# A change to a kernel

A Trainium2 kernel in Tile. Each change is traced through the code before it is run; then its result is given, and at the end why.

## The reference

~~~python
import jax, jax.numpy as jnp
from jax import lax
import numpy as np
D_MODEL = 1024
BATCH = 1
SEQ = 2048
DEPTH = 1
GRID_W = 64
HEAD_DIM = 64
A_HEADS = D_MODEL // (2 * HEAD_DIM)
A_KV_HEADS = A_HEADS // 4
A_WINDOW = 128
A_BLOCK = 128
B_HEADS = D_MODEL // (2 * HEAD_DIM)
B_KH_MAX = 8
B_KW = 16
D_FF = 4 * D_MODEL
EPS = 1e-6
A_WIDTH = A_HEADS * HEAD_DIM
A_KV_WIDTH = A_KV_HEADS * HEAD_DIM
B_WIDTH = B_HEADS * HEAD_DIM
IN_WIDTH = A_WIDTH + 2 * A_KV_WIDTH + 3 * B_WIDTH + 2 * D_MODEL
kernel_name = "hybrid_window_gqa_natten_gated_encoder"
def rms_norm(x, g):
    xf = x.astype(jnp.float32)
    var = jnp.mean(xf * xf, axis=-1, keepdims=True)
    return (xf * lax.rsqrt(var + EPS)).astype(x.dtype) * g
def alibi_slopes(n):
    return 2.0 ** (-8.0 * jnp.arange(1, n + 1, dtype=jnp.float32) / n)
def windowed_gqa(q, k, v, sink):
    b, s, _, d = q.shape
    nb = s // A_BLOCK
    grp = A_HEADS // A_KV_HEADS
    qb = q.reshape(b, nb, A_BLOCK, A_KV_HEADS, grp, d)
    pad = ((0, 0), (A_BLOCK, A_BLOCK), (0, 0), (0, 0))
    kp = jnp.pad(k, pad)
    vp = jnp.pad(v, pad)
    slopes = alibi_slopes(A_HEADS).reshape(A_KV_HEADS, grp)
    sink_f = sink.astype(jnp.float32).reshape(A_KV_HEADS, grp)
    scale = d ** -0.5
    def block(i):
        qi = qb[:, i]
        ki = lax.dynamic_slice_in_dim(kp, i * A_BLOCK, 3 * A_BLOCK, axis=1)
        vi = lax.dynamic_slice_in_dim(vp, i * A_BLOCK, 3 * A_BLOCK, axis=1)
        q_pos = i * A_BLOCK + jnp.arange(A_BLOCK)
        k_pos = (i - 1) * A_BLOCK + jnp.arange(3 * A_BLOCK)
        dist = jnp.abs(q_pos[:, None] - k_pos[None, :])
        valid = (dist <= A_WINDOW) & (k_pos[None, :] >= 0) & (k_pos[None, :] < s)
        sc = jnp.einsum('bqkgd,bskd->bkgqs', qi, ki).astype(jnp.float32) * scale
        sc = sc - slopes[:, :, None, None] * dist.astype(jnp.float32)
        sc = jnp.where(valid, sc, -jnp.inf)
        sink_col = jnp.broadcast_to(sink_f[None, :, :, None, None], sc.shape[:-1] + (1,))
        p = jax.nn.softmax(jnp.concatenate([sc, sink_col], axis=-1), axis=-1)[..., :-1]
        return jnp.einsum('bkgqs,bskd->bqkgd', p.astype(v.dtype), vi)
    out = lax.map(block, jnp.arange(nb))
    return jnp.moveaxis(out, 0, 1).reshape(b, s, A_WIDTH)
def neighborhood_attn(q, k, v, rpb):
    b, s, h, d = q.shape
    rows = s // GRID_W
    kh = min(B_KH_MAX, rows)
    qg = q.reshape(b, rows, GRID_W, h, d)
    kg = k.reshape(b, rows, GRID_W, h, d)
    vg = v.reshape(b, rows, GRID_W, h, d)
    cols = jnp.arange(GRID_W)
    col_start = jnp.clip(cols - B_KW // 2, 0, GRID_W - B_KW)
    col_idx = col_start[:, None] + jnp.arange(B_KW)[None, :]
    dc = col_idx - cols[:, None] + (B_KW - 1)
    rpb_f = rpb.astype(jnp.float32)
    scale = d ** -0.5
    def row(r):
        r0 = jnp.clip(r - kh // 2, 0, rows - kh)
        kr = lax.dynamic_slice_in_dim(kg, r0, kh, axis=1)
        vr = lax.dynamic_slice_in_dim(vg, r0, kh, axis=1)
        kn = kr[:, :, col_idx]
        vn = vr[:, :, col_idx]
        qr = lax.dynamic_index_in_dim(qg, r, axis=1, keepdims=False)
        sc = jnp.einsum('bchd,brckhd->bhcrk', qr, kn).astype(jnp.float32) * scale
        dr = r0 + jnp.arange(kh) - r + (B_KH_MAX - 1)
        bias = rpb_f[:, dr[:, None, None], dc[None, :, :]]
        sc = sc + jnp.transpose(bias, (0, 2, 1, 3))[None]
        p = jax.nn.softmax(sc.reshape(b, h, GRID_W, kh * B_KW), axis=-1)
        p = p.reshape(b, h, GRID_W, kh, B_KW).astype(v.dtype)
        return jnp.einsum('bhcrk,brckhd->bchd', p, vn)
    out = lax.map(row, jnp.arange(rows))
    return jnp.moveaxis(out, 0, 1).reshape(b, s, B_WIDTH)
def setup_inputs(seed: int = 0) -> dict:
    key = jax.random.key(seed)
    ks = jax.random.split(key, 14)
    f32 = jnp.float32
    def nrm(k, shape, scale):
        return jax.random.normal(k, shape, f32) * scale
    return {
        "x": nrm(ks[0], (BATCH, SEQ, D_MODEL), 1.0),
        "norm_mix": 1.0 + nrm(ks[1], (DEPTH, D_MODEL), 0.02),
        "w_in": nrm(ks[2], (DEPTH, D_MODEL, IN_WIDTH), D_MODEL ** -0.5),
        "b_gate": nrm(ks[3], (DEPTH, 2 * D_MODEL), 0.01),
        "sink": nrm(ks[4], (DEPTH, A_HEADS), 0.5),
        "rpb": nrm(ks[5], (DEPTH, B_HEADS, 2 * B_KH_MAX - 1, 2 * B_KW - 1), 0.1),
        "w_proj_a": nrm(ks[6], (DEPTH, A_WIDTH, D_MODEL), A_WIDTH ** -0.5),
        "w_proj_b": nrm(ks[7], (DEPTH, B_WIDTH, D_MODEL), B_WIDTH ** -0.5),
        "w_out": nrm(ks[8], (DEPTH, D_MODEL, D_MODEL), D_MODEL ** -0.5),
        "norm_mlp": 1.0 + nrm(ks[9], (DEPTH, D_MODEL), 0.02),
        "w_up": nrm(ks[10], (DEPTH, D_MODEL, D_FF), D_MODEL ** -0.5),
        "w_down": nrm(ks[11], (DEPTH, D_FF, D_MODEL), D_FF ** -0.5),
        "norm_final": 1.0 + nrm(ks[12], (D_MODEL,), 0.02),
    }
def reference(x, norm_mix, w_in, b_gate, sink, rpb, w_proj_a, w_proj_b, w_out,
              norm_mlp, w_up, w_down, norm_final):
    b, s, _ = x.shape
    sizes = [A_WIDTH, A_KV_WIDTH, A_KV_WIDTH, B_WIDTH, B_WIDTH, B_WIDTH, D_MODEL, D_MODEL]
    offsets = [int(o) for o in np.cumsum(sizes)[:-1]]
    for l in range(DEPTH):
        h = rms_norm(x, norm_mix[l])
        z = h @ w_in[l]
        q_a, k_a, v_a, q_b, k_b, v_b, g_a, g_b = jnp.split(z, offsets, axis=-1)
        y_a = windowed_gqa(q_a.reshape(b, s, A_HEADS, HEAD_DIM),
                           k_a.reshape(b, s, A_KV_HEADS, HEAD_DIM),
                           v_a.reshape(b, s, A_KV_HEADS, HEAD_DIM), sink[l])
        y_b = neighborhood_attn(q_b.reshape(b, s, B_HEADS, HEAD_DIM),
                                k_b.reshape(b, s, B_HEADS, HEAD_DIM),
                                v_b.reshape(b, s, B_HEADS, HEAD_DIM), rpb[l])
        gates = jax.nn.sigmoid((jnp.concatenate([g_a, g_b], axis=-1) + b_gate[l])
                               .astype(jnp.float32)).astype(x.dtype)
        merged = (gates[..., :D_MODEL] * (y_a @ w_proj_a[l])
                  + gates[..., D_MODEL:] * (y_b @ w_proj_b[l]))
        x = x + merged @ w_out[l]
        h2 = rms_norm(x, norm_mlp[l])
        x = x + jnp.square(jax.nn.relu(h2 @ w_up[l])) @ w_down[l]
    return rms_norm(x, norm_final)
_drawn_inputs = setup_inputs
def setup_inputs(seed=0):
    import zlib
    import numpy as np
    out = dict(_drawn_inputs(seed))
    spreads = {}
    factors = {'norm_mix': 8.0,
     'b_gate': 39.19,
     'sink': 8.0,
     'rpb': 6.998,
     'norm_mlp': 9.203,
     'norm_final': 8.252}
    for name, (base, spread) in spreads.items():
        noise = np.random.default_rng([zlib.crc32(name.encode()), seed]).standard_normal(out[name].shape)
        drawn = base * np.exp(spread * noise) if base else spread * noise
        out[name] = __import__('jax').numpy.asarray(drawn.astype(out[name].dtype))
    for name, factor in factors.items():
        out[name] = (out[name] * factor).astype(out[name].dtype)
    return out
~~~

## The kernel

This version passes the check below. Parts that the changes do not touch are left out, as marked.

~~~python
# ... lines 1 to 4 stand in the diff
from concourse.masks import make_identity
from concourse._compat import with_exitstack
F32 = mybir.dt.float32
F32R = mybir.dt.float32r
AF = mybir.ActivationFunctionType
ALU = mybir.AluOpType
PSUM = bass.MemoryType.PSUM
DRAM = bass.MemoryType.DRAM
D = 1024
S = 2048
HD = 64
AH = 8
BH = 8
FF = 4096
EPS = 1e-6
P = 128
KC = D // P
NB = 4
BT = 512
ROWS = 32
GW = 64
NEG = -1.0e30
O_QA, O_KA, O_VA, O_QB, O_KB, O_VB, O_GA, O_GB = 0, 512, 640, 768, 1280, 1792, 2304, 3328
B_R0 = [0, 4, 12, 20]
B_NR = [12, 16, 16, 12]
B_C0 = [0, 8, 24, 40]
B_W = [24, 32, 32, 24]
B_USE = [(0, 1), (0, 2), (0, 2), (1, 2), (1, 2), (2, 2), (2, 2), (3, 1)]
T_ROWS = 26
T_RO = 12
T_COFF = [8, 8, 8, 15]
T_W = [24, 32, 32, 24]
JT = [0, 1, 1, 2]
IT = [0, 1, 1, 2]
def bias_layout():
    off, at = {}, 0
    start = []
    for j in (0, 1, 3):
        start.append(at)
        for i in (0, 1, 3):
            off[(JT[j], IT[i])] = at - start[-1]
            at += B_NR[i] * B_W[j]
        start.append(at)
    return off, start, at
def host_constants():
    import numpy as np
# ... lines 51 to 54 left out
    off, start, total = bias_layout()
    mb = np.zeros((128, total), np.float32)
    at = 0
    for j in (0, 1, 3):
        for i in (0, 1, 3):
# ... lines 60 to 62 left out
            kc = B_C0[j] + np.arange(B_W[j])
            rs = np.clip(r - 4, 0, ROWS - 8)
            cs = np.clip(c - 8, 0, GW - 16)
            okr = (kr[None] >= rs[:, None]) & (kr[None] < rs[:, None] + 8)
            okc = (kc[None] >= cs[:, None]) & (kc[None] < cs[:, None] + 16)
            ok = okr[:, None, :, None] & okc[None, :, None, :]
            n = B_NR[i] * B_W[j]
            mb[:, at : at + n] = np.where(ok.reshape(128, n), np.float32(0), np.float32(NEG))
            at += n
    return da, mb
@with_exitstack
def encoder_layer(ctx, tc, x, norm_mix, w_in, b_gate, sink, rpb, w_pa, w_pb, w_out,
                  norm_mlp, w_up, w_down, norm_final, dist_a, mask_b, out):
    nc = tc.nc
    V, A, G, PE, SY = nc.vector, nc.scalar, nc.gpsimd, nc.tensor, nc.sync
    def pool(name, side=None, space=None, stack=None):
        kw = {"reuse_waits": "tile"} if space is not DRAM else {}
        if side:
            kw["side"] = side
        if space:
            kw["space"] = space
        return (stack or ctx).enter_context(tc.tile_pool(name=name, bufs=1, **kw))
    cp = pool("cp", side="left")
    wp = pool("wp", side="right")
    dp = pool("dp", space=DRAM)
    pp = pool("pp", space=PSUM)
    n_ps = [0]
    def psum(tag, bufs):
        n_ps[0] += 1
        return pp.tile([P, 512], F32, tag=tag, bufs=bufs, name=f"{tag}_{n_ps[0]}")
    n_t = [0]
    def T(pl, shape, dt, tag, bufs):
        n_t[0] += 1
        return pl.tile(shape, dt, tag=tag, bufs=bufs, name=f"{tag}_{n_t[0]}")
    ident = cp.tile([P, P], F32, name="ident")
    make_identity(nc, ident)
    g_mix = cp.tile([P, KC], F32, name="g_mix")
# ... lines 100 to 107 stand in the diff
    def bcast(ap1d, n):
        return bass.AP(ap1d.tensor, ap1d.offset, [[0, P], [1, n]])
    qs_a = [dp.tile([2, P, S], F32, name=f"qs_a{t}") for t in range(4)]
    qs_b = [dp.tile([2, P, S], F32, name=f"qs_b{t}") for t in range(4)]
# ... lines 112 to 118 stand in the diff
    x2d = [dp.tile([BT, D], F32, name=f"x2d{b}") for b in range(NB)]
    tabs = [dp.tile([BH, T_ROWS * w], F32, name=f"tab{n}") for n, w in enumerate((24, 32, 24))]
    pending = []
    def put(dst, src):
        pending.append((dst, src))
    def flush(keep=0):
        while len(pending) > keep:
            A.dma_start(*pending.pop(0))
# ... lines 127 to 139 stand in the diff
        return w[:, c : c + n]
    def mm3(ps, lh, ll, rh, rl, first, last):
        PE.matmul(ps, lh, rh, start=first, stop=False)
        PE.matmul(ps, lh, rl, start=False, stop=False)
        PE.matmul(ps, ll, rh, start=False, stop=last)
    def feature_tile(ps, hl, pages):
        hi, lo = pages
# ... lines 147 to 179 stand in the diff
                                   op0=ALU.mult, op1=ALU.subtract)
    def pages_of(pl, tag, bufs):
        return ([T(pl, [P, 4, BT], F32R, tag, bufs) for _ in range(2)],
                [T(pl, [P, 4, BT], F32R, tag, bufs) for _ in range(2)])
    s_h1 = ExitStack()
    s_h0 = ExitStack()
    s_x = ExitStack()
# ... lines 187 to 207 stand in the diff
            feature_tile(ps, hl, hp[b])
            th = T(wp, [P, BT], F32, "z", 2)
            tl = T(pl, [P, BT], F32, "el", 2)
            if tiled:
                pv = ps.rearrange("p (r j c) -> p j r c", r=8, j=4)
                hv, lv, hr, lr = (flipped(t) for t in (th, tl, th.bitcast(F32R), tl.bitcast(F32R)))
                A.copy(hr, pv)
                V.tensor_tensor(out=lr, in0=pv, in1=hv, op=ALU.subtract)
            else:
                A.activation(th.bitcast(F32R), ps, AF.Copy, scale=scale)
                V.scalar_tensor_tensor(out=tl.bitcast(F32R), in0=ps, scalar=scale, in1=th,
                                       op0=ALU.mult, op1=ALU.subtract)
            flush()
            for e in range(2):
                for z, t in enumerate((th, tl)):
                    put(dst[e, z * 64 : z * 64 + 64, b * BT : (b + 1) * BT], t[e * 64 : e * 64 + 64, :])
            yield
    def v_tile(pl, col, dst):
        hl = slice_of([(cols(w_in[0], col), KC)])
        yield
        for b in range(NB):
            ps = psum("mm", 3)
            feature_tile(ps, hl, hp[b])
            vt = T(wp, [P, BT], F32, "z", 2)
            A.copy(vt, ps)
            p2 = psum("mm", 3)
            for t in range(4):
                PE.transpose(p2[:, t * P : (t + 1) * P], vt[:, t * P : (t + 1) * P], ident)
            flush()
            v2 = T(pl, [P, 4, 2, 2, 64], F32, "v2", 1)
            p2v = p2.rearrange("p (t e d) -> p t e d", t=4, e=2)
            A.copy(v2[:, :, :, 0].bitcast(F32R), p2v)
            V.tensor_tensor(out=v2[:, :, :, 1].bitcast(F32R), in0=p2v, in1=v2[:, :, :, 0], op=ALU.subtract)
            put(dst[b * BT : (b + 1) * BT].rearrange("(t p) e d -> p t (e d)", p=P),
# ... lines 242 to 248 stand in the diff
        if b + 1 < NB:
            make_h(b + 1)
        for f in first:
            next(f, None)
    for f in first:
        next(f, None)
    flush()
    s_x.close()
    s_a = ExitStack()
    ap_ = pool("ap", side="left", stack=s_a)
    rp = rpb[0]
    for n, (w, lo_rel) in enumerate(((24, -8), (32, -8), (24, -15))):
        tb = T(ap_, [BH, T_ROWS, w], F32, "v2", 1)
        G.memset(tb, 0.0)
        ncol = min(w, 15 - lo_rel + 1)
        first = 15 + lo_rel
        SY.dma_start(tb[:, T_RO - 7 : T_RO + 8, 0:ncol], rp[:, :, first : first + ncol])
        SY.dma_start(tabs[n], tb.rearrange("h r w -> h (r w)"))
    dist = T(ap_, [P, 384], F32, "dist", 1)
    SY.dma_start(dist, dist_a)
    bias_a = [None] * 2
    def make_bias_a(g):
        t = T(ap_, [P, 4, 384], F32, "biasa", 1)
# ... lines 272 to 277 stand in the diff
        n = hi - lo
        base = (i - 1) * P
        q = T(ap_, [P, 4, P], F32R, "qa", 2)
        for t in range(2):
            SY.dma_start(q[:, 2 * t : 2 * t + 2, :].bitcast(F32),
                         qs_a[2 * g + t][:, :, i * P : (i + 1) * P].rearrange("e p t -> p e t"))
        ka = T(ap_, [P, 2, 384], F32R, "ka", 2)
        SY.dma_start(ka[:, 0, lo:hi].bitcast(F32), ks_a[g, :, base + lo : base + hi])
        SY.dma_start(ka[0:64, 1, lo:hi].bitcast(F32), ks_a[g, 64:128, base + lo : base + hi])
        SY.dma_start(ka[64:128, 1, lo:hi].bitcast(F32), ks_a[g, 0:64, base + lo : base + hi])
        v = T(ap_, [P, 3, P], F32R, "va", 3)
        SY.dma_start(v[:, c0:c1, :].bitcast(F32),
                     vs_a[base + lo : base + hi, g, :].rearrange("(c p) d -> p c d", p=P))
        s = T(ap_, [P, 4, 384], F32, "sa", 3)
        st = T(ap_, [P, 5, 4], F32, "sta", 4)
        mx, nm, sm, es, ri = (st[:, k, :] for k in range(5))
        for h in range(4):
            ps = psum("s", 2)
            PE.matmul(ps[:, :n], q[:, h, :], ka[:, 0, lo:hi], start=True, stop=False)
            PE.matmul(ps[:, :n], q[:, h, :], ka[:, 1, lo:hi], start=False, stop=True)
            V.tensor_tensor_reduce(out=s[:, h, lo:hi], in0=ps[:, :n], in1=bias_a[g][:, h, lo:hi], scale=1.0,
                                   scalar=sink_t[:, 4 * g + h : 4 * g + h + 1], op0=ALU.add, op1=ALU.max,
                                   accum_out=mx[:, h : h + 1])
        V.tensor_scalar(nm, mx, -1.0, None, ALU.mult)
        V.tensor_tensor(out=es, in0=sink_t[:, 4 * g : 4 * g + 4], in1=nm, op=ALU.add)
        A.activation(es, es, AF.Exp)
        for h in range(4):
            A.activation(s[:, h, lo:hi], s[:, h, lo:hi], AF.Exp, bias=nm[:, h : h + 1], accum_out=sm[:, h : h + 1])
        V.tensor_tensor(out=sm, in0=sm, in1=es, op=ALU.add)
        V.reciprocal(ri, sm)
        for h in range(4):
            G.tensor_scalar(s[:, h, lo:hi], s[:, h, lo:hi], ri[:, h : h + 1], 1.0, ALU.mult, ALU.mult)
        yield
        po = psum("av", 1)
        for c in range(c0, c1):
            pt = psum("pt", 2)
            for h in range(4):
                PE.transpose(pt[:, h * P : (h + 1) * P], s[:, h, c * P : (c + 1) * P], ident)
            ph = T(ap_, [P, 512], F32R, "ph", 3)
            pl = T(ap_, [P, 512], F32R, "pl", 3)
# ... lines 318 to 324 stand in the diff
        flush()
        put(y_a[g].rearrange("(h d) t -> d h t", d=64)[:, :, i * P : (i + 1) * P],
            t.rearrange("d (h q) -> d h q", h=4))
    def chain(gens):
        now = None
        for g in gens:
            next(g)
            if now is not None:
# ... lines 333 to 367 stand in the diff
        for b in blocks:
            ps = psum("mm", 3)
            feature_tile(ps, hl, hp[b])
            z = T(wp, [P, BT], F32, "z", 2)
# ... lines 372 to 381 stand in the diff
    boff, bstart, btotal = bias_layout()
    masks = T(bp, [P, btotal], F32, "masks", 1)
    SY.dma_start(masks, mask_b)
    jstart = {0: bstart[0], 1: bstart[2], 2: bstart[4]}
    jlen = {0: bstart[1] - bstart[0], 1: bstart[3] - bstart[2], 2: bstart[5] - bstart[4]}
    def make_bias_b(h, jt):
        j = (0, 1, 3)[jt]
        w = B_W[j]
        t = T(bp, [P, 1280], F32, "biasb", 2)
        for i in (0, 1, 3):
            n = B_NR[i] * w
            o = boff[(jt, IT[i])]
            first = h * T_ROWS * w + (B_R0[i] - 8 * i - 7 + T_RO) * w + (B_C0[j] - 16 * j - 15 + T_COFF[j])
            src = bass.AP(tabs[jt].tensor, tabs[jt].offset + first, [[w, 8], [1, 16], [1, n]])
            SY.dma_start(t[:, o : o + n], src)
        G.tensor_tensor(out=t[:, : jlen[jt]], in0=t[:, : jlen[jt]],
                        in1=masks[:, jstart[jt] : jstart[jt] + jlen[jt]], op=ALU.add)
        return t
    def load_k(h):
        k = T(bp, [P, S], F32R, "kb", 2)
        SY.dma_start(k.bitcast(F32), ks_b[h // 2][h % 2])
        return k
    def attn_b(h, j, k, bias):
        e, t = h % 2, h // 2
        w, jt = B_W[j], JT[j]
        kp = 4 * w
        q = T(bp, [P, 2, 4, P], F32R, "qb", 3)
        qv = qs_b[t][e].rearrange("p (i j t) -> p i j t", i=4, j=4)[:, :, j, :]
        SY.dma_start(q[:, 0].bitcast(F32), qv)
        SY.dma_start(q[0:64, 1].bitcast(F32), qv[64:128])
# ... lines 412 to 421 stand in the diff
        s = []
        for i in range(4):
            n = B_NR[i] * w
            ps = psum("s", 2)
            for z in range(2):
                PE.matmul(ps[:, :n], q[:, z, i, :], kv[:, B_R0[i] : B_R0[i] + B_NR[i], B_C0[j] : B_C0[j] + w],
                          start=z == 0, stop=z == 1)
            o = boff[(jt, IT[i])]
            si = T(bp, [P, 512], F32, "sb", 10)
            V.tensor_tensor_reduce(out=si[:, :n], in0=ps[:, :n], in1=bias[:, o : o + n], scale=1.0, scalar=-3.0e38,
                                   op0=ALU.add, op1=ALU.max, accum_out=mx[:, i : i + 1])
            s.append(si)
        V.tensor_scalar(nm, mx, -1.0, None, ALU.mult)
        for i in range(4):
            n = B_NR[i] * w
            A.activation(s[i][:, :n], s[i][:, :n], AF.Exp, bias=nm[:, i : i + 1], accum_out=sm[:, i : i + 1])
        V.reciprocal(ri, sm)
        for i in range(4):
            n = B_NR[i] * w
            G.tensor_scalar(s[i][:, :n], s[i][:, :n], ri[:, i : i + 1], 1.0, ALU.mult, ALU.mult)
        yield
        flush()
        po = psum("av", 1)
        first = True
        for pair in range(4):
            pt = psum("pt", 2)
            at, pieces = 0, []
            for c in (2 * pair, 2 * pair + 1):
                i0, ni = B_USE[c]
                for i in range(i0, i0 + ni):
                    rr = (4 * c - B_R0[i]) * w
                    PE.transpose(pt[:kp, at + (i - i0) * P : at + (i - i0 + 1) * P], s[i][:, rr : rr + kp], ident)
                pieces.append((c, i0, ni, at))
                at += ni * P
            ph = T(bp, [P, 512], F32R, "phb", 3)
            pl = T(bp, [P, 512], F32R, "plb", 3)
            A.copy(ph[:kp, :at], pt[:kp, :at])
            V.tensor_tensor(out=pl[:kp, :at], in0=pt[:kp, :at], in1=ph[:kp, :at].bitcast(F32), op=ALU.subtract)
            if pair == 0:
# ... lines 461 to 470 stand in the diff
        put(y_b[t].rearrange("(e d) (i j t) -> e d i j t", e=2, i=4, j=4)[e, :, :, j, :],
            y.rearrange("d (i t) -> d i t", i=4))
    def all_b():
        for h in range(BH):
            k = load_k(h)
            for j in range(4):
                if j != 2:
                    bias = make_bias_b(h, JT[j])
                u = attn_b(h, j, k, bias)
                next(u)
                yield u
    def ahead_of(units, n):
        ready = []
        for u in units:
            ready.append(u)
            if len(ready) > n:
# ... lines 487 to 502 stand in the diff
    pwo = pool("pwo", side="left", stack=s_wo)
    wo = []
    def load_wo(n):
        raw = T(wp, [P, KC, P], F32, "raw", 2)
        rv = raw.rearrange("p k f -> p (k f)")
        SY.dma_start(rv, w_out[0][n * P : (n + 1) * P, :])
        hl = T(pwo, [P, 2, D], F32R, "wo", 8)
        A.copy(hl[:, 0], rv)
        V.tensor_tensor(out=hl[:, 1], in0=rv, in1=hl[:, 0].bitcast(F32), op=ALU.subtract)
        wo.append(hl)
# ... lines 513 to 534 stand in the diff
            hl = slice_of([(cols(w_pa[0], f * P), 4), (cols(w_pb[0], f * P), 4)])
            parts = []
            for n in range(2):
                ps = psum("mm" if n == 0 else "s", 3 if n == 0 else 2)
                for c in range(4):
                    mm3(ps, hl[:, 0, 4 * n + c, :], hl[:, 1, 4 * n + c, :], yh[n][:, c], yl[n][:, c], c == 0, c == 3)
                g = T(wp if n else p4, [P, BT], F32, "z", 2)
                SY.dma_start(g, zg[b][0][n, f * P : (f + 1) * P, :])
                A.activation(g, g, AF.Sigmoid, bias=bg[:, 8 * n + f : 8 * n + f + 1])
                V.tensor_tensor(out=g, in0=ps, in1=g, op=ALU.mult)
                parts.append(g)
            G.tensor_tensor(out=parts[0], in0=parts[0], in1=parts[1], op=ALU.add)
            A.copy(mh[:, f], parts[0])
            V.tensor_tensor(out=ml[:, f], in0=parts[0], in1=mh[:, f].bitcast(F32), op=ALU.subtract)
# ... lines 549 to 591 stand in the diff
    old = None
    for m in range(2):
        acc = []
        for grp in range(NG):
            last = grp == NG - 1
            ats, wds = [], []
            if last and m == 0:
                nxt = x2_tiles(mp, "xin", 8, 2)
                normalised(mp, nxt)
            for f in range(grp * GF, (grp + 1) * GF):
# ... lines 602 to 610 stand in the diff
                    r = T(wp, [P, BT], F32, "z", 2)
                    A.activation(r, ps, AF.Relu)
                    V.tensor_tensor(out=r, in0=r, in1=r, op=ALU.mult)
                    A.copy(at[:, 0, b * BT : (b + 1) * BT], r)
                    G.tensor_tensor(out=at[:, 1, b * BT : (b + 1) * BT], in0=r,
                                    in1=at[:, 0, b * BT : (b + 1) * BT].bitcast(F32), op=ALU.subtract)
                ats.append(at)
                wds.append(wd)
# ... lines 619 to 625 stand in the diff
                    if b == 3:
# ... lines 627 to 633 stand in the diff
                    for n in range(GF):
# ... lines 635 to 641 stand in the diff
        "norm_mlp", "w_up", "w_down", "norm_final"]
_OUTS = [((1, 2048, 1024), "float32")]
def kernel(**inputs):
    import numpy as _np
    import concourse.bacc as _bacc
    import concourse.tile as _tile
    from concourse import mybir as _mybir
    from concourse.bass_utils import run_bass_kernel_spmd as _run
    nc = _bacc.Bacc("TRN2", target_bir_lowering=False, num_devices=1, dynamic_dma_scratch_size=1024)
    arrays, args = {}, []
    named = [(n, _np.ascontiguousarray(inputs[n])) for n in _INS]
    named += list(zip(("dist_a", "mask_b"), host_constants()))
    for name, a in named:
        arrays[f"in_{name}_dram"] = a
        args.append(nc.dram_tensor(f"in_{name}_dram", a.shape, _mybir.dt.from_np(a.dtype), kind="ExternalInput").ap())
    for i, (shape, dtype) in enumerate(_OUTS):
        dt = _mybir.dt.from_np(_np.dtype(dtype))
        args.append(nc.dram_tensor(f"out_{i}_dram", shape, dt, kind="ExternalOutput").ap())
    with _tile.TileContext(nc, schedule_with_timeline_sim=True) as tc:
        encoder_layer(tc, *args)
    r = _run(nc, [arrays], core_ids=[0])
    got = tuple(r.results[0][f"out_{i}_dram"] for i in range(len(_OUTS)))
    return got[0]
~~~

## The check

Each version is built for the chip and then run in the instruction-level simulator with its race detector on. The run must end, and the outputs must be finite and agree with the reference within bounds. A version can fail by a data race, a semaphore race, a deadlock, NaN or inf, wrong values, a read of memory that it has not written, or a refusal by the build. The simulator fills memory that was never written with NaN and refuses most reads of bytes that still belong to an earlier tile. Tile gives a tile its slot at its first write; tiles of one tag take their slots in the order in which the code first writes them, while other ready work may be reordered; a deadlock over slots is found when the kernel is built.

## Change 1, to the kernel above

~~~diff
--- before.py
+++ after.py
@@ -1,4 +1,4 @@
-from contextlib import ExitStack
+from contextlib import ExitStack, nullcontext
 import concourse.bass as bass
 import concourse.tile as tile
 from concourse import mybir
@@ -100,8 +100,11 @@
     g_mlp = cp.tile([P, KC], F32, name="g_mlp")
     bg = cp.tile([P, 16], F32, name="bg")
     sink_t = cp.tile([P, AH], F32, name="sink_t")
-    half = cp.tile([P, 1], F32, name="half")
-    G.memset(half, -0.5)
+    power = cp.tile([P, 1], F32, name="power")
+    G.memset(power, -0.5)
+    warm = cp.tile([P, 1], F32, name="warm")
+    G.memset(warm, 1.0)
+    A.activation(warm, warm, AF.Square)
     def flipped(t):
         (step, n), _ = t.ap
         return bass.AP(t.tensor, t.offset + P - 1, [[step, n], [P, 4], [-16, 8], [-1, 16]])
@@ -112,7 +115,7 @@
     ks_a = dp.tile([2, P, S], F32, name="ks_a")
     ks_b = [dp.tile([2, P, S], F32, name=f"ks_b{t}") for t in range(4)]
     vs_a = dp.tile([S, 2, P], F32, name="vs_a")
-    vs_b = [dp.tile([S, 2, P], F32, name=f"vs_b{t}") for t in range(4)]
+    vs_b = dp.tile([S, BH, P], F32, name="vs_b")
     zg = [[dp.tile([2, D, BT], F32, name=f"zg{b}")] for b in range(NB)]
     y_a = [dp.tile([256, S], F32, name=f"y_a{g}") for g in range(2)]
     y_b = [dp.tile([P, S], F32, name=f"y_b{t}") for t in range(4)]
@@ -127,13 +130,13 @@
     def split_weights(raw, hl):
         A.copy(hl[:, 0], raw)
         G.tensor_tensor(out=hl[:, 1], in0=raw, in1=hl[:, 0].bitcast(F32), op=ALU.subtract)
-    def slice_of(parts):
+    def slice_of(parts, pl=wp):
         raw = T(wp, [P, KC, P], F32, "raw", 2)
         at = 0
         for ap, n in parts:
             SY.dma_start(raw[:, at : at + n, :], ap.rearrange("(k p) f -> p k f", p=P))
             at += n
-        hl = T(wp, [P, 2, KC, P], F32R, "whl", 2)
+        hl = T(pl, [P, 2, KC, P], F32R, "whl", 2 if pl is wp else 1)
         split_weights(raw, hl)
         return hl
     def cols(w, c, n=P):
@@ -147,33 +150,29 @@
         for k in range(KC):
             mm3(ps, hl[:, 0, k, :], hl[:, 1, k, :], hi[k // 4][:, k % 4, :], lo[k // 4][:, k % 4, :],
                 k == 0, k == KC - 1)
+    last_dma = [None]
     def load_tile(pl, tag, bufs, rows):
-        halves = []
+        t = T(pl, [P, D], F32, tag, bufs)
+        last_dma[0] = SY.dma_start(t, rows).ins
+        return t
+    def rstd_of(pl, t):
+        st = T(pl, [P, 4], F32, "st", 4)
+        junk = T(pl, [P, 512], F32, "junk", 1)
         for n in range(2):
-            t = T(pl, [P, BT], F32, tag, bufs)
-            SY.dma_start(t, rows[:, n * BT : (n + 1) * BT])
-            halves.append(t)
-        return halves
-    def rstd_of(pl, halves):
-        st = T(pl, [P, 4], F32, "st", 4)
-        for n, t in enumerate(halves):
-            junk = T(pl, [P, BT], F32, "junk", 1)
-            A.activation(junk, t, AF.Square, accum_out=st[:, n : n + 1])
-        G.tensor_tensor(out=st[:, 2:3], in0=st[:, 0:1], in1=st[:, 1:2], op=ALU.add)
-        G.tensor_scalar(st[:, 2:3], st[:, 2:3], 1.0 / D, EPS, ALU.mult, ALU.add)
-        G.tensor_tensor(out=st[:, 3:4], in0=st[:, 2:3], in1=half, op=ALU.pow)
-        return st[:, 3:4]
+            A.activation(junk, t[:, n * 512 : (n + 1) * 512], AF.Square, accum_out=st[:, n : n + 1])
+        r = st[:, 2 : 3]
+        V.scalar_tensor_tensor(out=r, in0=st[:, 0:1], scalar=D * EPS, in1=st[:, 1:2], op0=ALU.add, op1=ALU.add)
+        G.tensor_tensor(out=r, in0=r, in1=power, op=ALU.pow)
+        return r
     def normalised(pl, tiles):
-        for halves in tiles:
-            r = rstd_of(pl, halves)
-            for t in halves:
-                V.tensor_scalar(t, t, r, None, ALU.mult)
-    def transposed(tiles, gain, pages, tag, bufs):
+        for t in tiles:
+            V.tensor_scalar(t, t, rstd_of(pl, t), float(D) ** 0.5, ALU.mult, ALU.mult)
+    def transposed(tiles, gain, pages, banks):
         hi, lo = pages
         for k in range(KC):
-            ps = psum(tag, bufs)
+            ps = psum(*banks[k % len(banks)])
             for t in range(4):
-                PE.transpose(ps[:, t * P : (t + 1) * P], tiles[t][k // 4][:, (k % 4) * P : (k % 4 + 1) * P], ident)
+                PE.transpose(ps[:, t * P : (t + 1) * P], tiles[t][:, k * P : (k + 1) * P], ident)
             h, l = hi[k // 4][:, k % 4, :], lo[k // 4][:, k % 4, :]
             A.activation(h, ps, AF.Copy, scale=gain[:, k : k + 1])
             V.scalar_tensor_tensor(out=l, in0=ps, scalar=gain[:, k : k + 1], in1=h.bitcast(F32),
@@ -187,21 +186,22 @@
     h1 = pool("h1", side="left", stack=s_h1)
     h0 = pool("h0", side="left", stack=s_h0)
     xp = pool("xp", side="left", stack=s_x)
-    with nc.allow_non_contiguous_dma(reason="small per-feature vectors"):
-        A.dma_start(g_mix, norm_mix[0].rearrange("(k p) -> p k", p=P))
-        A.dma_start(g_mlp, norm_mlp[0].rearrange("(k p) -> p k", p=P))
-        A.dma_start(bg, b_gate[0].rearrange("(k p) -> p k", p=P))
-    A.dma_start(sink_t, bcast(sink[0], AH))
     xf = x[0]
     hp = []
     def make_h(b):
         pg = pages_of(h1 if b else h0, "hT", 12 if b else 4)
-        tiles = [load_tile(xp, "xin", 16, xf[b * BT + t * P : b * BT + (t + 1) * P]) for t in range(4)]
+        tiles = [load_tile(xp, "xin", 8, xf[b * BT + t * P : b * BT + (t + 1) * P]) for t in range(4)]
+        if b == 0:
+            with tc.issue_after(last_dma[0]), nc.allow_non_contiguous_dma(reason="small per-feature vectors"):
+                SY.dma_start(g_mix, norm_mix[0].rearrange("(k p) -> p k", p=P))
+                SY.dma_start(g_mlp, norm_mlp[0].rearrange("(k p) -> p k", p=P))
+                SY.dma_start(bg, b_gate[0].rearrange("(k p) -> p k", p=P))
+                SY.dma_start(sink_t, bcast(sink[0], AH))
         normalised(xp, tiles)
-        transposed(tiles, g_mix, pg, "pt", 2)
+        transposed(tiles, g_mix, pg, (("pt", 2), ("s", 2), ("pt", 2), ("s", 2), ("av", 1)))
         hp.append(pg)
-    def qk_tile(pl, col, dst, scale, tiled=False):
-        hl = slice_of([(cols(w_in[0], col), KC)])
+    def qk_tile(pl, col, dst, scale, tiled=False, whl=wp):
+        hl = slice_of([(cols(w_in[0], col), KC)], whl)
         yield
         for b in range(NB):
             ps = psum("mm", 3)
@@ -242,7 +242,7 @@
                 v2.rearrange("p t e z d -> p t (e z d)"))
             yield
     make_h(0)
-    first = [qk_tile(xp, O_KA, ks_a, 1.0), v_tile(xp, O_VA, vs_a)]
+    first = [qk_tile(xp, O_KA, ks_a, 1.0), v_tile(xp, O_VA, vs_a), qk_tile(xp, O_QA, qs_a[0], 0.125, whl=xp)]
     for f in first:
         next(f)
     for b in range(NB):
@@ -272,6 +272,7 @@
         for h in range(4):
             G.tensor_scalar(t[:, h], dist, 2.0 ** -(4 * g + h + 1), 1.0, ALU.mult, ALU.mult)
         bias_a[g] = t
+    done = []
     def attn_a(g, i):
         c0, c1 = (1 if i == 0 else 0), (2 if i == 15 else 3)
         lo, hi = c0 * P, c1 * P
@@ -318,7 +319,8 @@
             A.copy(ph, pt)
             V.tensor_tensor(out=pl, in0=pt, in1=ph.bitcast(F32), op=ALU.subtract)
             PE.matmul(po, v[:, c, :], ph, start=c == c0, stop=False)
-            PE.matmul(po, v[:, c, :], pl, start=False, stop=c == c1 - 1)
+            last = PE.matmul(po, v[:, c, :], pl, start=False, stop=c == c1 - 1).ins
+        done.append(last)
         t = T(ap_, [64, 512], F32, "ya", 2)
         A.copy(t, po[64:128, :])
         V.tensor_tensor(out=t, in0=po[0:64, :], in1=t, op=ALU.add)
@@ -333,35 +335,42 @@
                 yield from now
             now = g
         yield from now
-    def drive(units, filler, share, ahead=1):
+    def drive(units, ahead=1):
         live = []
-        for n, u in enumerate(units):
+        for u in units:
             next(u)
             live.append(u)
             if len(live) > ahead:
                 next(live.pop(0), None)
-            for _ in range(share(n)):
-                next(filler, None)
         for u in live:
             next(u, None)
+    def paced(filler, total, rest, lag):
+        for n in range(total):
+            at = n * 32 // (total - rest) - lag if n < total - rest else 31
+            with tc.issue_after(done[at]) if at >= 0 else nullcontext():
+                next(filler, None)
+        for _ in filler:
+            pass
+        del done[:]
     def all_a():
         for g in range(2):
             make_bias_a(g)
             for i in range(16):
                 yield attn_a(g, i)
     flush()
-    for _ in chain([qk_tile(ap_, O_QA, qs_a[0], 0.125), qk_tile(ap_, O_QA + P, qs_a[1], 0.125)]):
+    for _ in chain([qk_tile(ap_, O_QA + P, qs_a[1], 0.125)]):
         pass
     flush()
     dense = [qk_tile(ap_, O_QA + 2 * P, qs_a[2], 0.125), qk_tile(ap_, O_QA + 3 * P, qs_a[3], 0.125)]
     for t in range(4):
         dense.append(qk_tile(ap_, O_QB + t * P, qs_b[t], 1.0, tiled=True))
         dense.append(qk_tile(ap_, O_KB + t * P, ks_b[t], 0.125))
-        dense.append(v_tile(ap_, O_VB + t * P, vs_b[t]))
     fill = chain(dense)
-    drive(all_a(), fill, lambda n: 2 if n % 4 != 3 else 1)
-    for _ in fill:
-        pass
+    drive(all_a())
+    last_a = done[-1]
+    paced(fill, 36, 0, 3)
+    flush()
+    s_a.close()
     def gate_tile(f, blocks):
         hl = slice_of([(cols(w_in[0], O_GA + f * P), KC)])
         yield
@@ -372,10 +381,33 @@
             A.copy(z, ps)
             A.dma_start(zg[b][0][f // 8, (f % 8) * P : (f % 8 + 1) * P, :], z)
             yield
-    for _ in chain(gate_tile(f, (0,)) for f in range(16)):
+    gates_0 = chain(gate_tile(f, (0,)) for f in range(16))
+    s_v = ExitStack()
+    vp = pool("vp", side="left", stack=s_v)
+    with tc.issue_after(last_a):
+        for _ in range(4):
+            next(gates_0)
+    hl = T(vp, [P, 2, KC, BT], F32R, "whl", 1)
+    for half in range(2):
+        raw = T(vp, [P, 4, BT], F32, "raw", 2)
+        SY.dma_start(raw, w_in[0][half * BT : half * BT + BT, O_VB : O_VB + BT].rearrange("(k p) f -> p k f", p=P))
+        split_weights(raw, hl[:, :, 4 * half : 4 * half + 4])
+    for tok in range(0, S, P):
+        ps = psum("mm", 3)
+        hi, lo = hp[tok // BT]
+        at = slice(tok % BT, tok % BT + P)
+        for k in range(KC):
+            mm3(ps, hi[k // 4][:, k % 4, at], lo[k // 4][:, k % 4, at], hl[:, 0, k, :], hl[:, 1, k, :], k == 0, k == KC - 1)
+        v2 = T(vp, [P, BH, 2, 64], F32, "v2", 2)
+        pv = ps.rearrange("p (e d) -> p e d", e=BH)
+        A.copy(v2[:, :, 0].bitcast(F32R), pv)
+        V.tensor_tensor(out=v2[:, :, 1].bitcast(F32R), in0=pv, in1=v2[:, :, 0], op=ALU.subtract)
+        flush()
+        put(vs_b[tok : tok + P], v2.rearrange("p e z d -> p e (z d)"))
+    flush()
+    s_v.close()
+    for _ in gates_0:
         pass
-    flush()
-    s_a.close()
     s_h0.close()
     s_b = ExitStack()
     bp = pool("bp", side="left", stack=s_b)
@@ -412,10 +444,10 @@
         SY.dma_start(q[64:128, 1].bitcast(F32), qv[0:64])
         yield
         v = T(bp, [P, 8, P], F32R, "vb", 2)
-        vsrc = vs_b[t].rearrange("(c r w) e d -> c r w e d", r=4, w=GW)
+        vsrc = vs_b.rearrange("(c r w) e d -> c r w e d", r=4, w=GW)
         for r in range(4):
             SY.dma_start(v[r * w : (r + 1) * w].bitcast(F32),
-                         vsrc[:, r, B_C0[j] : B_C0[j] + w, e, :].rearrange("c w d -> w c d"))
+                         vsrc[:, r, B_C0[j] : B_C0[j] + w, h, :].rearrange("c w d -> w c d"))
         st = T(bp, [P, 4, 4], F32, "stb", 4)
         mx, nm, sm, ri = (st[:, n, :] for n in range(4))
         kv = k.rearrange("p (r c) -> p r c", c=GW)
@@ -461,10 +493,11 @@
                 pieces.reverse()
             for c, i0, ni, o in pieces:
                 for z, src in enumerate((ph, pl)):
-                    PE.matmul(po[:, i0 * P : (i0 + ni) * P], v[:kp, c, :],
+                    last = PE.matmul(po[:, i0 * P : (i0 + ni) * P], v[:kp, c, :],
                               src[:kp, o : o + ni * P], start=first, stop=(c == 7 and z == 1),
-                              skip_group_check=True)
+                              skip_group_check=True).ins
                     first = False
+        done.append(last)
         y = T(bp, [64, BT], F32, "yb", 2)
         A.copy(y, po[64:128, :])
         V.tensor_tensor(out=y, in0=po[0:64, :], in1=y, op=ALU.add)
@@ -487,16 +520,32 @@
                 yield ready.pop(0)
         yield from ready
     fill = chain(gate_tile(f, (1, 2, 3)) for f in range(16))
-    for _ in range(2):
-        next(fill)
-    drive(ahead_of(all_b(), 1), fill, lambda n: 2 if n % 3 == 0 else 1)
+    drive(ahead_of(all_b(), 1))
     flush()
     s_b.close()
     pg_r = pool("pg_r", side="right")
     s_4 = ExitStack()
     p4 = pool("p4", side="right", stack=s_4)
-    for _ in fill:
-        pass
+    def load_y(b):
+        yh, yl = [], []
+        for n in range(2):
+            h = T(pg_r, [P, 4, BT], F32R, "page", 4)
+            l = T(pg_r, [P, 4, BT], F32R, "page", 4)
+            for c in range(4):
+                raw = T(p4, [P, BT], F32, "yraw", 2)
+                src = (y_a[c // 2][(c % 2) * P : (c % 2 + 1) * P] if n == 0 else y_b[c])[:, b * BT : (b + 1) * BT]
+                SY.dma_start(raw, src)
+                hc, lc = h[:, c], l[:, c]
+                if n == 1:
+                    raw = flipped(raw)
+                    hc, lc = (t.rearrange("p (r j c) -> p j r c", r=8, j=4) for t in (hc, lc))
+                A.copy(hc, raw)
+                V.tensor_tensor(out=lc, in0=raw, in1=hc.bitcast(F32), op=ALU.subtract)
+            yh.append(h)
+            yl.append(l)
+        return yh, yl
+    first_y = load_y(0)
+    paced(fill, 48, 6, 4)
     s_h1.close()
     h2e = pool("h2e", side="left")
     s_wo = ExitStack()
@@ -513,22 +562,7 @@
     def x2_tiles(pl, tag, bufs, b):
         return [load_tile(pl, tag, bufs, x2d[b][t * P : (t + 1) * P]) for t in range(4)]
     for b in range(NB):
-        yh, yl = [], []
-        for n in range(2):
-            h = T(pg_r, [P, 4, BT], F32R, "page", 4)
-            l = T(pg_r, [P, 4, BT], F32R, "page", 4)
-            for c in range(4):
-                raw = T(p4, [P, BT], F32, "yraw", 2)
-                src = (y_a[c // 2][(c % 2) * P : (c % 2 + 1) * P] if n == 0 else y_b[c])[:, b * BT : (b + 1) * BT]
-                SY.dma_start(raw, src)
-                hc, lc = h[:, c], l[:, c]
-                if n == 1:
-                    raw = flipped(raw)
-                    hc, lc = (t.rearrange("p (r j c) -> p j r c", r=8, j=4) for t in (hc, lc))
-                A.copy(hc, raw)
-                V.tensor_tensor(out=lc, in0=raw, in1=hc.bitcast(F32), op=ALU.subtract)
-            yh.append(h)
-            yl.append(l)
+        yh, yl = first_y if b == 0 else load_y(b)
         mh = T(p4, [P, KC, BT], F32R, "mh", 1)
         ml = T(p4, [P, KC, BT], F32R, "ml", 1)
         for f in range(8):
@@ -549,43 +583,45 @@
             if b == 0:
                 load_wo(f)
         if b == NB - 1:
-            tiles = x2_tiles(p4, "xr", 10, 1)
+            tiles = x2_tiles(p4, "xr", 5, 1)
             normalised(p4, tiles)
             h2_second = pages_of(pg_r, "page", 4)
-            transposed(tiles, g_mlp, h2_second, "av", 1)
+            transposed(tiles, g_mlp, h2_second, (("av", 1),))
         tiles = []
         for t in range(4):
             row0 = b * BT + t * P
-            halves = load_tile(p4, "xr", 10, xf[row0 : row0 + P])
+            xt = load_tile(p4, "xr", 5, xf[row0 : row0 + P])
             for c in range(2):
-                xt = halves[c]
+                xc = xt[:, c * BT : (c + 1) * BT]
                 ps = psum("pt", 2)
                 for k in range(KC):
                     mm3(ps, mh[:, k, t * P : (t + 1) * P], ml[:, k, t * P : (t + 1) * P],
                         wo[k][:, 0, c * BT : (c + 1) * BT], wo[k][:, 1, c * BT : (c + 1) * BT], k == 0, k == KC - 1)
-                V.tensor_tensor(out=xt, in0=ps, in1=xt, op=ALU.add)
-                flush()
-                put(x2d[b][t * P : (t + 1) * P, c * BT : (c + 1) * BT], xt)
-            tiles.append(halves)
+                V.tensor_tensor(out=xc, in0=ps, in1=xc, op=ALU.add)
+            flush()
+            put(x2d[b][t * P : (t + 1) * P], xt)
+            tiles.append(xt)
         if b == 0:
             h2_first = pages_of(h2e, "h2e", 4)
             flush()
             normalised(p4, tiles)
-            transposed(tiles, g_mlp, h2_first, "av", 1)
+            transposed(tiles, g_mlp, h2_first, (("av", 1),))
     flush()
     s_4.close()
     s_wo.close()
     mp = pool("mp", side="left")
     gf = mp.tile([P, D], F32, name="gf")
     SY.dma_start(gf, bcast(norm_final, D))
+    G.tensor_scalar(gf, gf, float(D) ** 0.5, 1.0, ALU.mult, ALU.mult)
     def finish(m, acc):
         for t in range(8):
             r = rstd_of(mp, acc[t])
+            row0 = (8 * m + t) * P
             for c in range(2):
-                V.scalar_tensor_tensor(out=acc[t][c], in0=acc[t][c], scalar=r,
+                half = acc[t][:, c * BT : (c + 1) * BT]
+                V.scalar_tensor_tensor(out=half, in0=half, scalar=r,
                                        in1=gf[:, c * BT : (c + 1) * BT], op0=ALU.mult, op1=ALU.mult)
-                row0 = (8 * m + t) * P
-                SY.dma_start(out[0, row0 : row0 + P, c * BT : (c + 1) * BT], acc[t][c])
+                SY.dma_start(out[0, row0 : row0 + P, c * BT : (c + 1) * BT], half)
     GF = 2
     NG = FF // P // GF
     pages = [h2_first, h2_second]
@@ -602,9 +638,9 @@
                 hl = slice_of([(cols(w_up[0], f * P), KC)])
                 raw = T(mp, [P, D], F32, "rawd", 2)
                 SY.dma_start(raw, w_down[0][f * P : (f + 1) * P, :])
-                wd = T(mp, [P, 2, D], F32R, "wd", 4)
+                wd = T(mp, [P, 2, D], F32R, "wd", 3)
                 split_weights(raw, wd)
-                at = T(mp, [P, 2, 2 * BT], F32R, "at", 4)
+                at = T(mp, [P, 2, 2 * BT], F32R, "at", 3)
                 for b in range(2):
                     ps = psum("mm", 3)
                     feature_tile(ps, hl, pages[b])
@@ -619,7 +655,7 @@
             if grp == 0:
                 if old is not None:
                     finish(0, old)
-                acc = x2_tiles(mp, "acc", 17, 2 * m) + x2_tiles(mp, "acc", 17, 2 * m + 1)
+                acc = x2_tiles(mp, "acc", 8, 2 * m) + x2_tiles(mp, "acc", 8, 2 * m + 1)
             if last and m == 0:
                 pages = []
                 for b in (2, 3):
@@ -627,7 +663,7 @@
                         nxt = x2_tiles(mp, "xin", 8, 3)
                         normalised(mp, nxt)
                     pages.append(pages_of(h2e, "h2e", 4) if b == 2 else pages_of(pg_r, "page", 4))
-                    transposed(nxt, g_mlp, pages[-1], "av", 1)
+                    transposed(nxt, g_mlp, pages[-1], (("mm", 3),))
             for t in range(8):
                 for c in range(2):
                     ps = psum("s" if c else "pt", 2)
@@ -635,7 +671,8 @@
                         mm3(ps, ats[n][:, 0, t * P : (t + 1) * P], ats[n][:, 1, t * P : (t + 1) * P],
                             wds[n][:, 0, c * BT : (c + 1) * BT], wds[n][:, 1, c * BT : (c + 1) * BT],
                             n == 0, n == GF - 1)
-                    V.tensor_tensor(out=acc[t][c], in0=ps, in1=acc[t][c], op=ALU.add)
+                    half = acc[t][:, c * BT : (c + 1) * BT]
+                    V.tensor_tensor(out=half, in0=ps, in1=half, op=ALU.add)
         old = acc
     finish(1, acc)
 _INS = ["x", "norm_mix", "w_in", "b_gate", "sink", "rpb", "w_proj_a", "w_proj_b", "w_out",
~~~

### Trace

1. Hunks in the diff's order.
   - Import: adds `nullcontext`.
   - `cp`: `half` becomes `power`; `warm` is added with a Square activation.
   - DRAM: the four `vs_b` tiles become one `[S, BH, P]`.
   - `slice_of` takes a pool for tag `whl`.
   - `load_tile`, `rstd_of`, `normalised`, `transposed`: whole-row `[P, D]` tiles, a sqrt(D) factor, a list of PSUM banks.
   - Prologue: gain loads move into `make_h(0)` on SP; `first` gains `qk_tile(xp, O_QA, qs_a[0], ...)`.
   - `attn_a`: collects each unit's last matmul in `done`.
   - `drive` loses its filler; `paced` is new; the calls around phase A are rewritten, with the V tiles taken out of `dense`.
   - New pool `vp`: a dense V pass writing `vs_b`.
   - `attn_b`: new `vs_b` index, `done` append.
   - After phase B: `load_y(0)` is moved ahead of `paced(fill, 48, 6, 4)`.
   - Output projection, `finish`, MLP: row tiles; `xr` 5, `wd` 3, `at` 3, `acc` 8; another bank for transposes.

2. Norm arithmetic. `r` is (s0 + D·EPS + s1)^-0.5, and `normalised` multiplies by `float(D) ** 0.5`. That product equals (mean + EPS)^-0.5. In `finish` no sqrt(D) is applied to `r`, but `gf` is scaled once by `G.tensor_scalar(gf, gf, float(D) ** 0.5, 1.0, ...)`. The pow runs on GpSimd with SBUF operands `r` and `power`, and `power` is filled by the memset before use. The V op has one immediate and [P,1] SBUF inputs on the same partitions, so the quadrant rule is met. Values agree.

3. `warm` is memset to 1.0 before its Square, so no unwritten read arises there.

4. `make_h(0)`: `last_dma[0]` is set by four `load_tile` calls before `issue_after(last_dma[0])`, and the four small loads are on SP, the same engine. `g_mix` is written before `transposed` reads it. PSUM budget: mm 3 + s 2 + pt 2 + av 1 = 8 banks, and the bank cycle uses the same tags with the same counts. Closed.

5. Three generators in `first`: each first `next` loads a slice. The first two take the two `wp` `whl` slots, the third takes the `xp` slot with bufs 1. Each b then advances all three, so no `whl` slot is needed again before the generators end. The third writes `qs_a[0]`. The later `chain([qk_tile(ap_, O_QA + P, qs_a[1], 0.125)])` writes `qs_a[1]` and is followed by `flush()`.

6. Phase A order, who writes `qs_a[2]` and `qs_a[3]`? Their only writers are the first two entries of `dense`: `qk_tile(ap_, O_QA + 2 * P, qs_a[2], 0.125), qk_tile(ap_, O_QA + 3 * P, qs_a[3], 0.125)`. These are generators, so nothing is traced until `fill` is advanced.

   Before the change `drive` advanced the filler inside the unit loop: shares 2, 2, 2, 1, 2 after units 0 to 4 give 9 steps. Each chained tile gives four yields, so the eight steps of the two Q tiles were traced, and flushed by later steps, long before unit 16.

   After the change the order is `fill = chain(dense)`, `drive(all_a())`, then `paced(fill, 36, 0, 3)`. `drive` contains only `next(u)`, `next(live.pop(0), None)` and the closing `next(u, None)`; it no longer touches the filler.

7. Run by hand. `all_a` gives g = 0 for i = 0..15, then g = 1 for i = 0..15.
   - Unit 0 (g=0, i=0): loads `qs_a[0]` and `qs_a[1]`, columns 0..127, both written.
   - Unit 15 (g=0, i=15): the same two, columns 1920..2047.
   - Unit 16 (g=1, i=0): `SY.dma_start(q[:, 2 * t : 2 * t + 2, :]..., qs_a[2 * g + t][:, :, i * P : (i + 1) * P]...)` reads `qs_a[2]` for t=0 and `qs_a[3]` for t=1.
   - Unit 31: the same two tiles, columns 1920..2047.

   At the trace of unit 16 the generators for `qs_a[2]` and `qs_a[3]` have not been started. No printed line writes them earlier, and both are DRAM tiles of pool `dp`, not inputs.

8. Could the scheduler bring the writes forward? Tile derives its edges from the order of tracing. Reads traced first leave a later write with a write-after-read edge, so the write stays behind the reads. `issue_after(done[at])` only adds edges that delay PE work: at n = 0, at = -3, `nullcontext`; at n = 18, at = 13; at n = 35, at = 28. Nothing turns the late store into a producer for unit 16. The left-out lines of `attn_a` head do not hide a producer, since both generators sit in `dense` and are advanced only in `paced`. The finding: 16 units read two DRAM tiles before any write to them.

9. How this shows: the tile is read while it has had no first write, with no slot and no contents. Reported as such it is an unwritten read. If the address were assigned anyway, the bytes are the simulator's NaN. The Trainium skill does not say which message comes first; the common cause is the unwritten read.

10. Remaining places. `dense` has 10 tiles, 40 steps, of which `paced` takes 36 with edges and the rest in the plain loop; `done` has 32 entries, so index 28 exists. `last_a` is taken before `del done[:]`.

11. The V pass: stationary `hi[...][:, k % 4, at]` is [feature, 128 tokens], moving `hl[:, 0, k, :]` is 512 wide, output 512 fp32 in one bank, which is the limit the Trainium skill's PSUM page states. The store layout is token, head, (z d), and `attn_b` reads head `h`, so V agrees. `flush()` precedes `s_v.close()`.

12. `load_y(0)` comes after `drive(ahead_of(all_b(), 1))` and `flush()`, so `y_a` and `y_b` are stored by then. Gate steps: 16·3 = 48, indices up to 31 of 32.

13. MLP: `acc` with 8 slots, `finish(0, old)` is traced before the new `x2_tiles`, so slots free in order. `xr` 5 serves four live rows plus one. `wd` and `at` at 3 hold the two of a group. No stall is seen.

14. Weighing: the read of `qs_a[2]` and `qs_a[3]` in units 16 to 31 holds on every schedule, and all other places close. Forecast: the version fails by a read of memory never written, with NaN or a slot deadlock as other faces of it.

Verdict before the run: it reads memory that it has not written, or goes out of bounds (chance of passing: 3 in 100).

### Result

The version produced NaN or inf.

~~~text
NonfiniteError: qs_a2_82 has 32768 nan elements, 100%
~~~

## Trying a fix

Steps 6 to 8 found this fault. The message's `qs_a2_82` is likely the load from `qs_a[2]`; its 32768 elements are one unit's slice, 2 · 128 · 128, all NaN. A repair must trace both Q producers and their stores before unit 16; the chain ahead of `drive(all_a())` already does this for `qs_a[1]`.

~~~diff
--- before.py
+++ after.py
@@ -359,8 +359,8 @@
                 yield attn_a(g, i)
     flush()
-    for _ in chain([qk_tile(ap_, O_QA + P, qs_a[1], 0.125)]):
+    for _ in chain([qk_tile(ap_, O_QA + t * P, qs_a[t], 0.125) for t in range(1, 4)]):
         pass
     flush()
-    dense = [qk_tile(ap_, O_QA + 2 * P, qs_a[2], 0.125), qk_tile(ap_, O_QA + 3 * P, qs_a[3], 0.125)]
+    dense = []
     for t in range(4):
         dense.append(qk_tile(ap_, O_QB + t * P, qs_b[t], 1.0, tiled=True))
@@ -369,5 +369,5 @@
     drive(all_a())
     last_a = done[-1]
-    paced(fill, 36, 0, 3)
+    paced(fill, 32, 0, 3)
     flush()
     s_a.close()
~~~

All three tiles are traced and flushed before phase A, so every unit loads written queries. The eight tiles left in `dense` give 32 steps; `at` runs from -3 to 28, inside the 32 entries of `done`. No tile size or buffer count changes, and `whl` still alternates over two slots. The remaining risk is a later fault that the NaN hid, in the new V pass or the row tiles; their layouts agree by hand. Chance of passing: 88 in 100.

The patched version passed the check.

The run confirms that the patch cures the fault; the patched version was not run on a chip. The patch gives up the eight steps of those two Q tiles as filler behind phase A: they are now traced ahead of all 32 units, although the first 16 do not read them. The other 32 steps are paced, 29 of them with an edge. No other printed place needs the same mend.

## Why change 1 failed

The rule is that a load must be traced after the store that fills its buffer. It comes from the code's order of reads and writes, together with the check's statement that unwritten memory holds NaN. A chip would be harmed too (not run): by the code, those loads come before any store, so 16 units would use whatever that DRAM held.

The trace in hindsight. The cause was reached; steps 6 and 7 decided it. Step 9 is false in letting "no slot" put the address in doubt: the message names a readable tile and counts the elements of one unit's slice of it, all NaN, so it had an address, and the NaN form that step 9 listed second is the one reported. Step 14 kept "a slot deadlock" as another face, but the build raised none.

Step 10 is false in "36 with edges": for n = 0 to 3, n · 32 // 36 gives 0, 0, 1 and 2, and less 3 each index is negative, so these four steps run under `nullcontext`. So 32 of the 36 steps take an edge. The pass of the patched version bears out that the other places close in this check.

To carry over. When interleaved filler work is moved behind the loop it used to fill, list each buffer the filler writes and check that no later unit of that loop reads it, here the second group's `qs_a[2]` and `qs_a[3]`.
